# A change to a kernel

A Trainium2 kernel in raw Bass. Each change is traced through the code before it is run; then its result is given, and at the end why.

## The inputs

From the reference program:

~~~python
D_MODEL = 1024
BATCH = 1
SEQ = 512
DEPTH = 1
D_MIX = D_MODEL
ATTN_WIDTH = D_MIX // 2
SSM_WIDTH = D_MIX - ATTN_WIDTH
QK_NOPE_DIM = 128
QK_ROPE_DIM = 64
V_HEAD_DIM = 128
N_ATTN_HEADS = ATTN_WIDTH // V_HEAD_DIM
Q_RANK = D_MODEL // 4
KV_RANK = D_MODEL // 8
ROPE_THETA = 10000.0
Q_BLOCK = 128
SSM_GROUP_CH = 16
SSM_GROUPS = SSM_WIDTH // SSM_GROUP_CH
SSM_STATE = 64
DT_MIN = 1e-3
DT_MAX = 1e-1
EPS = 1e-6
SPLITS = (Q_RANK, KV_RANK, QK_ROPE_DIM, ATTN_WIDTH, SSM_WIDTH, SSM_WIDTH)
D_IN = sum(SPLITS)
DEPTH_2 = 2
HEAD_DIM = 64
N_NSA_HEADS = 8
N_NSA_KV = 2
NSA_GROUP = N_NSA_HEADS // N_NSA_KV
N_FOX_HEADS = 8
MIX_WIDTH = (N_NSA_HEADS + N_FOX_HEADS) * HEAD_DIM
N_BRANCH = 3
CMP_LEN = 32
CMP_STRIDE = 16
CMP_HIDDEN = 256
SEL_BLOCK = 64
SEL_TOPK = 16
WINDOW = 512
SEL_Q_BLOCK = 32
ROPE_THETA_2 = 500000.0
ROPE_DIMS = HEAD_DIM // 4
D_FF = 4 * D_MODEL
NORM_EPS = 1e-6
NEG_INF = -1e30
FORCED_SCORE = 1e4
NSA_Q_COLS = N_NSA_HEADS * HEAD_DIM
def setup_inputs(seed=0):
    out = dict(first_inputs(seed))
    for name, value in second_inputs(seed + 1).items():
        if name != "x":
            out[name + "_2"] = value
    return out
def setup_inputs(seed=0):
    import zlib
    import numpy as np
    out = dict(_drawn_inputs(seed))
    spreads = {}
    factors = {'s5_lam_re': 200.0,
     'b_glu': 8.0,
     'b_nsa_gate_2': 36.326,
     'cmp_pos_k_2': 8.0,
     'cmp_b1_k_2': 64.0,
     'cmp_b2_k_2': 200.0,
     'cmp_b1_v_2': 8.0,
     'cmp_b2_v_2': 6.528,
     's5_lam_im': 24.896,
     's5_log_dt': 26.168,
     's5_b_re': 34.376,
     's5_b_im': 34.432,
     's5_c_re': 34.008,
     's5_c_im': 34.472}
    for name, (base, spread) in spreads.items():
        noise = np.random.default_rng([zlib.crc32(name.encode()), seed]).standard_normal(out[name].shape)
        drawn = base * np.exp(spread * noise) if base else spread * noise
        out[name] = __import__('jax').numpy.asarray(drawn.astype(out[name].dtype))
    for name, factor in factors.items():
        out[name] = (out[name] * factor).astype(out[name].dtype)
    return out
~~~

## The kernel

This version passes the check below. Parts that the changes do not touch are left out, as marked.

~~~python
# ... lines 1 to 5 stand in the diff
F32 = mybir.dt.float32
I32 = mybir.dt.int32
ALU = mybir.AluOpType
ACT = mybir.ActivationFunctionType
AX_X = mybir.AxisListType.X
P = 128
SEQ = 512
# ... lines 13 to 19 left out
G, CH, ST = 32, 16, 64
L = 8
NC = SEQ // L
NQ, GQ = 4, 8
# ... lines 24 to 58 left out
def constants():
# ... lines 60 to 69 left out
    col = np.zeros((P, 8), np.float32)
    col[:, 0] = np.tile(inv1, 4)
    col[:, 1] = np.tile(np.repeat([-1.0, 1.0], 32), 2)
    col[:, 2] = np.repeat([-1.0, 1.0], ST)
    return {
        "c_ident": np.eye(P, dtype=np.float32), "c_tri": tri, "c_cmask": cmask.reshape(P, T * 32),
        "c_valid": valid, "c_cos2": c2, "c_sin2": s2, "c_col": col,
# ... lines 77 to 82 stand in the diff
    "pos_in bglu_in angle trig rope_tab rope_ps rope_done "
    "bc_in cT_ps cT b_bar m1 m1T_ps w1T m3 tap_ps taps toep st_ps st_sb turn_ps turned state y_ps y_sb yT_ps yp "
# ... lines 85 to 94 left out
DG = 2 * G
DQ = 2 * GQ
NK = L + 1
def one_units(a, unit, colblock, quad, t_blocks, sem):
# ... lines 99 to 106 left out
    pieces = []
    for k in range(2):
        pieces.append((("q", k * 768, H1, NOPE), w[k, :, :, 0:NOPE]))
        pieces.append((("q", k * 768 + 512, H1, ROPE1), w[k, :, :, NOPE:NOPE + ROPE1]))
    unit("uq", 4, pieces, sem.rq_ps, 2)
# ... lines 112 to 114 left out
def build(nc, a, out, first=True, second=True):
# ... lines 116 to 124 left out
        "mixT_ps mixT_act mixT_dve up_ps relu relu_sq down "
        "act_chain dve_chain pool_chain out_done").split()
# ... lines 127 to 133 stand in the diff
            return ctx.enter_context(nc.sbuf_tensor(name, [parts, *free], F32))
        ps = [ctx.enter_context(nc.psum_tensor(f"ps{b}", [P, 512], F32)) for b in range(8)]
# ... lines 136 to 138 left out
        ident, swap2 = sb("ident", P), sb("swap2", P)
# ... lines 140 to 155 left out
        BIGW = 28672
        BIG = sb("BIG", BIGW)
        def carve(at, *shape):
            n = int(np.prod(shape))
            assert at + n <= BIGW, (at, n)
            v = BIG[:, at:at + n]
# ... lines 162 to 187 left out
        R_NORM, R_B1, R_POS, R_B2K, R_BF = 19, 51, 59, 123, 125
        def t_blocks(w, n):
# ... lines 190 to 196 stand in the diff
            unit(name, 4, pieces, sema, value)
        if first:
            one_units(a, unit, colblock, quad, t_blocks, sem)
        B1 = int(first)
        if second:
            for l in range(DEPTH):
                w = a["w_in_2"][l]
                at = 0
                pieces = []
                for c, n in ((C_VS, P), (C_VW, P), (C_GATE, NGATE), (C_FF, 8)):
                    pieces.append(((at, n), t_blocks(w, (c, c + n))))
                    at += n
                pj = lambda n: NPJ * l + n + 1
                quad(f"n1_{l}", pieces, sem.proj, pj(3))
# ... lines 211 to 232 left out
        by_name, at, owner, loads = {}, 0, [None] * NS, [0] * NS
        for u in units:
# ... lines 235 to 241 stand in the diff
                owner[s] = u
            loads[u.slot] += 16 * len(u.pieces)
            u.landed = loads[u.slot]
            by_name[u.name] = u
            at += u.slots
        def slots(u):
            return WR[:, u.slot:u.slot + u.slots, :].rearrange("p s n -> p (s n)")
        def arrived(pe, name):
            u = by_name[name]
            pe.wait_ge(wring[u.slot], u.landed)
            return slots(u)
        def block_of(name, pe, width=P):
            return arrived(pe, name).rearrange("p (k c) -> p k c", c=width)
        def norm_squares(act, v, x_count):
            for t in range(T):
                act.wait_ge(*x_count(t))
                if v or t:
                    act.wait_ge(sem.sq, T * v + t)
                if v and t == 0:
                    act.wait_ge(sem.rstd, T * v)
                nc.scalar.activation(junk if v + V0 else BIG[:, 6144:6144 + D], X[:, t, :], ACT.Square, accum_out=ss[:, t:t + 1]).then_inc(sem.sq, 1)
        def norm_rstd(pool, v):
            for t in range(T):
# ... lines 265 to 267 left out
                pool_link(nc.gpsimd.tensor_scalar(ms[:, t:t + 1], ss[:, t:t + 1], 1.0 / D, EPS, ALU.mult, ALU.add))
# ... lines 269 to 274 left out
        def norm_transpose(pe, v, t):
            pe.wait_ge(sem.xn, T * v + t + 1)
            for half in range(2):
# ... lines 278 to 280 left out
                for k in range(4):
                    last = nc.tensor.transpose(ps[i % 4][:, P * k:P * k + P],
                                               xn[:, t % 2, 512 * half + P * k:512 * half + P * k + P], ident[:])
                last.then_inc(sem.xT, 1)
        def norm_evacuate(dve, v, t, chunked):
            g0 = R_PRE1 if chunked else R_NORM + 8 * (v + V0 - 1)
            for half in range(2):
# ... lines 288 to 290 left out
                if chunked:
# ... lines 292 to 295 left out
                else:
                    last = nc.vector.tensor_tensor(
                        HT[:, 4 * half:4 * half + 4, P * t:P * t + P],
                        ps[i % 4][:].rearrange("p (k n) -> p k n", k=4),
                        gain[:, :, None].to_broadcast([P, 4, P]), ALU.mult)
                last.then_inc(sem.hT, 1)
        def norm_dve(dve, v, chunked=False):
            norm_scale(dve, v, 0)
            norm_scale(dve, v, 1)
            for t in range(T):
                norm_evacuate(dve, v, t, chunked)
                if t + 2 < T:
                    norm_scale(dve, v, t + 2)
# ... lines 309 to 318 left out
        def post_factor(pool, w, tile_half):
            last_e = {tile_half(e)[0]: e for e in range(8)}
            for t in range(T):
# ... lines 322 to 324 left out
                pool_link(nc.gpsimd.tensor_tensor(pms[:, t:t + 1], pss[:, t, 0:1], pss[:, t, 1:2], ALU.add))
                pool_link(nc.gpsimd.tensor_scalar(pms[:, t:t + 1], pms[:, t:t + 1], 1.0 / D, EPS, ALU.mult, ALU.add))
                nc.gpsimd.tensor_tensor(prstd[:, t:t + 1], pms[:, t:t + 1], neghalf[:, 0:1], ALU.pow)\
                    .then_inc(sem.post_rstd, 1)
        def post_add(dve, w, tile_half):
            dve.wait_ge(sem.postgain_in, 16 * (w + 1))
            last_e = {tile_half(e)[0]: e for e in range(8)}
            def add(t):
                dve.wait_ge(sem.post_rstd, T * w + t + 1)
                dve.wait_ge(sem.post_y, 8 * w + last_e[t] + 1)
                nc.vector.scalar_tensor_tensor(X[:, t, :], Y[:, t, :], prstd[:, t:t + 1], X[:, t, :],
                                               ALU.mult, ALU.add).then_inc(sem.x_new, 1)
            waiting = []
            for e in range(8):
# ... lines 339 to 342 left out
                if e == last_e[t]:
                    waiting.append(t)
                if len(waiting) > 1:
                    add(waiting.pop(0))
            for t in waiting:
                add(t)
# ... lines 349 to 359 left out
        def dve_link(ins, eng=nc.vector):
            chains["dve"] += 1
            ins.then_inc(sem.dve_chain, 1)
            eng.wait_ge(sem.dve_chain, chains["dve"])
# ... lines 364 to 371 left out
        if first:
# ... lines 373 to 376 left out
            UT = carve(9216, G, NC)
            W1 = carve(11264, DQ, P)
# ... lines 379 to 385 stand in the diff
            SA, SV = carve(21888, DQ, NC), carve(22912, DQ, NC)
            B1_, B2_ = carve(23936, DQ, CH), carve(24192, DQ, CH)
            BB, BW = carve(24448, DQ, CH), carve(24704, DQ, CH)
            C1_, C2_ = carve(24960, 2, P), carve(25216, 2, P)
# ... lines 390 to 399 stand in the diff
            DK = BIG[0:CH, 28400:28528].rearrange("p (g n) -> p g n", g=GQ)
            DECAY = BIG[:, 28528:28592]
            zss, zms, zrs = BIG[:, 28592:28594], BIG[:, 28594:28596], BIG[:, 28596:28604].rearrange("p (t n) -> p t n", n=2)
            QN, KN = carve(8192, H1, SEQ), carve(10240, H1, SEQ)
            QR, V1 = carve(12288, 2, SEQ), carve(13312, T, WIDE)
            COS1, SIN1 = BIG[:, 15360:15872], BIG[:, 15872:16384]
# ... lines 406 to 408 left out
            GTMP, BGLU = carve(24576, 2, WIDE), BIG[:, 25600:26112]
            ANG, ROT = carve(26112, 2, SEQ), carve(27136, 2, SEQ)
# ... lines 411 to 417 stand in the diff
        def one_small():
            return [(col[:], a["c_col"]), (swap1[:], a["c_swap1"]), (turn[:], a["c_turn"])]
        def one_params_dma(act):
# ... lines 421 to 424 left out
            act.dma_start(LDT, a["s5_log_dt"].rearrange("a d g -> a (d g)").to_broadcast([P, DG])).then_inc(sem.par_in, 16)
            act.dma_start(DROW, a["s5_d"][0].rearrange("(g h) -> g h", h=CH)).then_inc(sem.par_in, 16)
        def one_bc_dma(act, q):
            if q:
                act.wait_ge(sem.b_bar, q)
                act.wait_ge(sem.cT_ps, q)
            gs_ = slice(GQ * q, GQ * q + GQ)
            for d in range(2):
                re, im = (a[n][0, d, gs_].rearrange("g p h -> p g h") for n in ("s5_b_re", "s5_b_im"))
                for dst, parts in ((B1_, (re, im)), (B2_, (im, re))):
                    for o in range(2):
                        act.dma_start(dst[ST * o:ST * o + ST, GQ * d:GQ * d + GQ, :], parts[o]).then_inc(sem.bc_in, 16)
                re, im = (a[n][0, d, gs_].rearrange("g h p -> (g h) p") for n in ("s5_c_re", "s5_c_im"))
                for order, parts in enumerate(((re, im), (im, re))):
                    for o in range(2):
                        act.dma_start(CN[:, 2 * order + d, ST * o:ST * o + ST], parts[o]).then_inc(sem.bc_in, 16)
        N_BC = 16 * 2 * 8
        def one_pe(pe):
            pe.wait_ge(sem.par_in, 16 * 6)
            for i in range(2):
                nc.tensor.transpose(ps[6][:, DG * i:DG * i + DG], LAM[:, i, :], ident[0:DG, 0:DG])
            nc.tensor.transpose(ps[6][0:CH, P:P + G], DROW, ident[0:G, 0:G]).then_inc(sem.par_ps, 1)
# ... lines 447 to 460 left out
            pe.wait_ge(sem.par, 1)
            for b in range(4):
                for g in range(8):
                    last = nc.tensor.transpose(ps[4 + b][:, NC * g:NC * g + NC], U8[:, 8 * b + g, :], ident[0:NC, 0:NC])
# ... lines 465 to 468 left out
            for m in range(T):
# ... lines 470 to 472 left out
                for k in range(4):
                    last = nc.tensor.transpose(ps[4 + m][:, P * k:P * k + P], ZN[:, m % 2, P * k:P * k + P], ident[:])
# ... lines 475 to 506 stand in the diff
                    lo = ps[4 + b][0:CH, P * j:P * j + P]
                    nc.tensor.matmul(lo, BB[:, GQ + g, :], M3[:, GQ + g, CH:NK * CH], start=True, stop=True)
                    nc.tensor.matmul(lo[:, P - CH:P], BB[:, g, :], M3[:, g, 0:CH], start=False, stop=True,
                                     skip_group_check=True)
# ... lines 511 to 544 stand in the diff
                    last = nc.tensor.transpose(ps[4 + b][0:NC, P * j:P * j + P], YS[:, NC * g:NC * g + NC], ident[:])
                last.then_inc(sem.yT_ps, 1)
        def glu_pe(pe):
            pe.wait_ge(sem.ge, 1)
            pe.wait_ge(sem.yp, 2 * NQ)
            pe.wait_ge(sem.y_sb, NQ)
            pe.wait_ge(sem.turned, 4 * NQ)
            for m in range(T):
                for k in range(4):
                    last = nc.tensor.transpose(ps[m][:, P * k:P * k + P], YG[:, m, P * k:P * k + P], ident[:])
# ... lines 555 to 561 left out
        def latent_pe(pe):
            wq = arrived(pe, "uq")
# ... lines 564 to 594 left out
        def attention_pe(pe):
# ... lines 596 to 600 left out
            for u in range(NU1 + 4):
                if u < NU1:
# ... lines 603 to 605 left out
                    tok = slice(P * m, P * m + P)
# ... lines 607 to 611 left out
                if 0 <= w < NU1:
# ... lines 613 to 615 left out
                    for b in range(T):
                        last = nc.tensor.transpose(ps[3 + w % 2][:, P * b:P * b + P], PR1[:, w % 2, P * b:P * b + P], ident[:])
# ... lines 618 to 644 left out
        TT2 = nc.vector.tensor_tensor
        TS = nc.vector.tensor_scalar
        def reduce_angle(x, t1, t2):
            dve_link(TS(t1, x, 1.0 / TWO_PI, ROUND, ALU.mult, ALU.add))
            dve_link(TS(t1, t1, ROUND, None, ALU.subtract))
            for part in (PI2_A, PI2_B, PI2_C):
                dve_link(nc.vector.scalar_tensor_tensor(x, t1, -part, x, ALU.mult, ALU.add))
            dve_link(TS(t1, x, PI_SAFE, -PI_SAFE, ALU.min, ALU.max))
            dve_link(TS(t2, t1, -1.0, None, ALU.mult))
            dve_link(TT2(t2, t2, t1, ALU.max))
            return TS(t2, t2, -1.0, float(np.float32(np.pi / 2)), ALU.mult, ALU.add)
        def cmul(out_c, out_s, ac, as_, bc, bs, t1, t2):
# ... lines 657 to 661 left out
            dve_link(TT2(out_s, out_s, t2, ALU.add))
        def one_params(dve):
            LR, LI, TH, ER, SN, CS_, DEN, T1, T2 = (PA[:, i, :] for i in range(9))
            UC, US, EA = PA[:, 9:18, :], PA[:, 18:27, :], PA[:, 27:36, :]
            dve.wait_ge(sem.par_ps, 1)
            TS(LR, ps[6][:, 0:DG], -1e-4, None, ALU.min)
            nc.vector.tensor_copy(LI, ps[6][:, DG:2 * DG])
            dve_link(nc.vector.tensor_copy(DT_, ps[6][0:CH, P:P + G]))
# ... lines 670 to 677 left out
            dve_link(TS(T1, T1, 1.0, None, ALU.subtract))
# ... lines 679 to 682 left out
            dve_link(TT2(CRE, CRE, T2, ALU.add))
# ... lines 684 to 686 left out
            dve_link(TT2(DEN, DEN, T1, ALU.add))
# ... lines 688 to 690 left out
            dve_link(TS(CIM, CIM, col[:, 2:3], None, ALU.mult))
# ... lines 692 to 696 left out
            while n < L:
                b = lambda v: v[:, n:n + 1, :].to_broadcast([P, n, DG])
                t1, t2 = TMP[:, 0:n * DG].rearrange("p (n g) -> p n g", g=DG), TMP[:, 512:512 + n * DG].rearrange("p (n g) -> p n g", g=DG)
# ... lines 700 to 706 left out
            for n in range(5):
                c, s = WP[:, 0, n, :], WP[:, 1, n, :]
                cmul(WP[:, 0, n + 1, :], WP[:, 1, n + 1, :], c, s, c, s, TMP[:, 0:DG], TMP[:, DG:2 * DG])
            nc.vector.tensor_copy(T1, T1).then_inc(sem.par, 1)
            dve.wait_ge(sem.par, 1)
        def by_group(v, q, d):
            return v[:, :, G * d + GQ * q:G * d + GQ * q + GQ].rearrange("p k g -> p g k")
        def s5_prepare(dve, q):
            def pg(v, width):
                w = v.rearrange("p (d g) -> p d g", d=2)[:, :, GQ * q:GQ * q + GQ]
                return w[:, :, :, None].to_broadcast([P, 2, GQ, width])
            four = lambda v: v.rearrange("p (d g) n -> p d g n", d=2)
            if q:
                dve.wait_ge(sem.state, 3 * q)
            nc.vector.memset(CC[:, :, 0:1], 1.0)
            dve_link(nc.vector.memset(SS_[:, :, 0:1], 0.0))
            for s in range(6):
                n = 2 ** s
                t = TMP[:, 0:DQ * n].rearrange("p (d g n) -> p d g n", d=2, n=n)
                t2 = four(SA)[:, :, :, 0:n]
# ... lines 727 to 730 left out
            if q:
                dve.wait_ge(sem.tap_ps, 2 * q)
# ... lines 733 to 737 left out
            dve_link(TT2(t2, pg(CIM, CH), four(B1_), ALU.mult))
            TT2(four(BB), four(BB), t, ALU.add)
# ... lines 740 to 746 stand in the diff
                t = TMP[:, 0:GQ * P].rearrange("p (g k n) -> p g k n", g=GQ, n=CH)
                ar = by_group(AR, q, d)[:, :, step][:, :, :, None].to_broadcast([P, GQ, L, CH])
                ai = by_group(AI, q, d)[:, :, step][:, :, :, None].to_broadcast([P, GQ, L, CH])
                bb = BB[:, GQ * d:GQ * d + GQ, None, :].to_broadcast([P, GQ, L, CH])
                bw = BW[:, GQ * d:GQ * d + GQ, None, :].to_broadcast([P, GQ, L, CH])
                TT2(m, ar, bb, ALU.mult)
                dve_link(TT2(t, ai, bw, ALU.mult))
                last = nc.vector.scalar_tensor_tensor(
                    M1[:, GQ * d:GQ * d + GQ, :].rearrange("p g n -> p (g n)"), TMP[:, 0:GQ * P], col[:, 2:3],
                    M1[:, GQ * d:GQ * d + GQ, :].rearrange("p g n -> p (g n)"), ALU.mult, ALU.add)
                if d == 0:
# ... lines 758 to 770 stand in the diff
                ar = by_group(AR, q, d)[:, :, step][:, :, :, None].to_broadcast([P, GQ, NK, CH])
                ai = by_group(AI, q, d)[:, :, step][:, :, :, None].to_broadcast([P, GQ, NK, CH])
                c1 = C1_[:, d, :].rearrange("p (g n) -> p g n", g=GQ)[:, :, None, :].to_broadcast([P, GQ, NK, CH])
                c2 = C2_[:, d, :].rearrange("p (g n) -> p g n", g=GQ)[:, :, None, :].to_broadcast([P, GQ, NK, CH])
                TT2(m, ar, c1, ALU.mult)
                dve_link(TT2(t, ai, c2, ALU.mult))
                last = TT2(m, m, t, ALU.add)
                if d == 0:
                    dve_link(last)
# ... lines 780 to 803 stand in the diff
                                                        SV[:, GQ * d + g, :], 0.0, ALU.mult, ALU.add)
                last.then_inc(sem.state, 1)
            for d in range(2):
                dve.wait_ge(sem.state, 3 * q + d + 1)
                dve.wait_ge(sem.turn_ps, 4 * q + d + 3)
                TT2(flat(SV, d), flat(CC, d), flat(SA, d), ALU.mult)
                dve_link(TT2(ps[2 + d][:], ps[2 + d][:], flat(SS_, d), ALU.mult))
# ... lines 811 to 816 stand in the diff
                for i in range(2):
                    c = CH * (GQ * q + 4 * b)
                    dst = YP[NC * i:NC * i + NC, :, c:c + 4 * CH].rearrange("p m (g n) -> p m g n", g=4)
# ... lines 820 to 827 stand in the diff
            for m in range(T):
                dve.wait_ge(sem.za_rstd, m + 1)
# ... lines 830 to 832 left out
                TS(z[:, 0:256], ps[m][:, 0:256], zrs[:, m, 0:1], None, ALU.mult)
                TS(z[:, 256:384], ps[m][:, 256:384], zrs[:, m, 1:2], None, ALU.mult)
                nc.vector.tensor_copy(z[:, 384:448], ps[m][:, 384:448])
                nc.vector.tensor_copy(z[:, 448:512], ps[m][:, 384:448]).then_inc(sem.zn, 1)
# ... lines 837 to 845 stand in the diff
            dve.wait_ge(sem.pos_in, 16)
            dve.wait_ge(sem.bglu_in, 16)
            ang = ANG[:, 0, :]
            dve_link(nc.vector.tensor_copy(ANG[:, 1, :].rearrange("p (i c) -> p i c", i=L), POS.rearrange("p (c i) -> p i c", i=L)))
            dve_link(TS(ang, ANG[:, 1, :], col[:, 0:1], None, ALU.mult))
            reduce_angle(ang, ROT[:, 0, :], ROT[:, 1, :]).then_inc(sem.angle, 1)
            dve.wait_ge(sem.trig, 2)
            TS(SIN1, SIN1, col[:, 1:2], None, ALU.mult).then_inc(sem.rope_tab, 1)
            dve.wait_ge(sem.rope_tab, 1)
            for m in range(T):
# ... lines 856 to 858 left out
                TT2(GTMP[:, m % 2, :], ps[4 + m][:], BGLU, ALU.add).then_inc(sem.glu_x, 1)
# ... lines 860 to 862 left out
            for r in range(3):
# ... lines 864 to 868 left out
                TT2(raw, ROT[:, r % 2, :], ps[b][:], ALU.add).then_inc(sem.rope_done, 1)
# ... lines 870 to 873 left out
            for u in range(NU1 + 4):
# ... lines 875 to 886 left out
                if z >= 0 and z % 4 == 3:
# ... lines 888 to 892 left out
                    for m in range(T):
                        last = TS(O1[:, m, P * h:P * h + P], ps[5 + h % 2][:, P * m:P * m + P], r[:, m:m + 1], None, ALU.mult)
# ... lines 895 to 904 left out
        def mix1_copy(dve, i, m, row, k0):
            dve.wait_ge(sem.m1ix_ps, i + 1)
            dst = HT[:, k0:k0 + 4, :].rearrange("p k (c i) -> p k i c", i=L)[:, :, 2 * m:2 * m + 2, :]
            for k in range(4):
                last = TS(dst[:, k, :, :], ps[i][:, P * k:P * k + P].rearrange("p (i c) -> p i c", i=2),
                          cols[:, row + k:row + k + 1], None, ALU.mult)
            last.then_inc(sem.m1ix, 1)
        def znT_copy(dve, m):
            dve.wait_ge(sem.znT_ps, m + 1)
            src = ps[4 + m][:].rearrange("p (k n) -> p k n", k=4)
            TT2(ZT[:, 0:3, P * m:P * m + P], src[:, 0:3, :], cols[:, R_QN:R_QN + 3, None].to_broadcast([P, 3, P]), ALU.mult)
# ... lines 916 to 918 left out
            TT2(YG[:, m, :], YG[:, m, :], GTMP[:, m % 2, :], ALU.mult).then_inc(sem.glu_y, 1)
# ... lines 920 to 925 stand in the diff
            act.wait_ge(sem.par_exp, 1)
            for k in range(NK):
                nc.scalar.activation(EA[:, k, :], ER, ACT.Exp, scale=float(k)).then_inc(sem.amp, 1)
# ... lines 929 to 937 stand in the diff
                    dst = U8[:, :, CH * (2 * m + i):CH * (2 * m + i) + CH]
                    last = nc.scalar.activation(dst, ps[m][NC * i:NC * i + NC, :].rearrange("p (g n) -> p g n", g=G), ACT.Copy)
# ... lines 940 to 943 left out
            for m in range(T):
# ... lines 945 to 947 left out
                act_link(nc.scalar.activation(JUNK_Z[:, 0:256], ps[m][:, 0:256], ACT.Square, accum_out=zss[:, 0:1]))
                nc.scalar.activation(JUNK_Z[:, 0:128], ps[m][:, 256:384], ACT.Square, accum_out=zss[:, 1:2]).then_inc(sem.za_sq, 1)
                if m < T - 1:
                    act.wait_ge(sem.za_sq, m + 1)
# ... lines 952 to 957 stand in the diff
                    if b == 0:
# ... lines 959 to 980 stand in the diff
            act.dma_start(POS, a["positions"].to_broadcast([P, SEQ])).then_inc(sem.pos_in, 16)
            act.dma_start(BGLU, a["b_glu"].to_broadcast([P, WIDE])).then_inc(sem.bglu_in, 16)
# ... lines 983 to 988 left out
            for h in range(H1):
                act.wait_ge(sem.qn_ps, h + 1)
                nc.scalar.activation(QN[:, h, :], ps[h][:], ACT.Copy, scale=-SCALE1).then_inc(sem.qn, 1)
            for r in range(2):
                act.wait_ge(sem.rq_ps, r + 1)
                nc.scalar.activation(QR[:, r, :], ps[4 + r][:], ACT.Copy, scale=-SCALE1).then_inc(sem.rq, 1)
            for h in range(H1):
                act.wait_ge(sem.kn_ps, h + 1)
                nc.scalar.activation(KN[:, h, :], ps[h][:], ACT.Copy).then_inc(sem.kn, 1)
            for m in range(T):
                act.wait_ge(sem.v1_ps, m + 1)
                nc.scalar.activation(V1[:, m, :], ps[m][:], ACT.Copy).then_inc(sem.v1, 1)
# ... lines 1001 to 1016 left out
        def one_pool(pool):
            norm_rstd(pool, 0)
            for m in range(T):
                pool.wait_ge(sem.za_sq, m + 1)
                pool_link(nc.gpsimd.tensor_scalar(zms[:, 0:1], zss[:, 0:1], 1.0 / Q_RANK, EPS, ALU.mult, ALU.add))
                pool_link(nc.gpsimd.tensor_scalar(zms[:, 1:2], zss[:, 1:2], 1.0 / KV_RANK, EPS, ALU.mult, ALU.add))
                nc.gpsimd.tensor_tensor(zrs[:, m, :], zms, neghalf[:, 0:2], ALU.pow).then_inc(sem.za_rstd, 1)
            for o in range(2):
                for m in range(T):
                    pool.wait_ge(sem.mixer_sq, T * o + m + 1)
                    pool_link(nc.gpsimd.tensor_scalar(ams[:, m:m + 1], ass[:, o, m:m + 1], 1.0 / WIDE, EPS, ALU.mult, ALU.add))
# ... lines 1028 to 1030 left out
        def q_of(kind, h, t):
            tok = slice(P * t, P * t + P)
# ... lines 1033 to 1342 left out
        def x_tile(i, t):
            n = B1 + i
            return (sem.x_new, T * (n - 1) + t + 1) if n else (x_in[t], 16)
        def two_dve(dve, l):
# ... lines 1347 to 1379 left out
            def cmp_softmax(t):
# ... lines 1381 to 1394 left out
                nc.vector.tensor_tensor(pv, pv, csum[:, :, None].to_broadcast([P, NH, 32]), ALU.mult).then_inc(sem.cs_p, 1)
# ... lines 1396 to 1416 left out
            nc.vector.tensor_tensor_scan(ffc[:], ones[0:8, 0:1].to_broadcast([8, SEQ]), ffz[:], 0.0, ALU.mult, ALU.add).then_inc(sem.ff_cum, 1)
# ... lines 1418 to 1432 left out
            for u in range(NU + 4):
                if u < NU:
# ... lines 1435 to 1441 left out
                    nc.vector.tensor_tensor_reduce(SM[:, u % 3, 0:w], ps[u % 3][:, 0:w], tri[:, SEQ - w:SEQ], 1.0,
                                                   3.0e38, ALU.add, ALU.min, mn[:, t:t + 1]).then_inc(sem.s_masked, 1)
# ... lines 1444 to 1451 left out
                if z >= 0 and z % 4 == 3:
# ... lines 1453 to 1461 left out
                    for t in range(T):
# ... lines 1463 to 1466 left out
                        else:
                            last = nc.vector.scalar_tensor_tensor(dst, src, r[:, t:t + 1], dst, ALU.mult, ALU.add)
# ... lines 1469 to 1472 left out
            norm_dve(dve, v + 1)
            post_add(dve, w0 + 1, MLP)
        def two_pool(pool, l):
# ... lines 1476 to 1482 left out
            for i in range(2):
                pool.wait_ge(sem.proj_sb, NPJ * l + 5 + i)
                r0 = R_POS + 32 * i + LP * l
                for g in range(KVG):
                    src = window(X2[i], g)
                    last = nc.gpsimd.tensor_tensor(E[i][:, :, NCMP * g:NCMP * g + NCMP], src,
                                                   cols[:, r0:r0 + LP, None].to_broadcast([P, LP, NCMP]), ALU.add)
# ... lines 1490 to 1521 left out
        for l in range(DEPTH):
            small += [(gbias[:, l, :], a["b_nsa_gate_2"][l:l + 1, :].to_broadcast([P, NGATE])),
                      (b2v[:, l, :], a["cmp_b2_v_2"][l:l + 1, :].to_broadcast([P, HD])),
# ... lines 1525 to 1530 left out
        block = ctx.enter_context(nc.Block())
        @block.sync
        def _(sp):
            for u in units:
                for s, n in u.free:
                    sp.wait_ge(s, n)
                for where, src in u.pieces:
                    dst = slots(u)
                    if where is not None:
                        width = 512 if u.slots == 4 else P
# ... lines 1541 to 1545 left out
                    elif len(src.shape) == 3:
                        dst = dst.rearrange("p (k c) -> p k c", c=src.shape[2])[:, 0:src.shape[1], :]
# ... lines 1548 to 1553 stand in the diff
            nc.gpsimd.memset(neghalf[:], -0.5).then_inc(sem.const_set, 1)
            nc.gpsimd.memset(rows[:], 0.0).then_inc(sem.wrows_zero, 1)
# ... lines 1556 to 1567 left out
        def _(act):
            act.dma_start(ident[:], a["c_ident"]).then_inc(sem.consts_in, 16)
# ... lines 1570 to 1583 left out
            def post_gain(w, src):
                if w:
                    act.wait_ge(sem.post_y, 8 * w)
                act.dma_start(postg[:], src.to_broadcast([P, D])).then_inc(sem.postgain_in, 16)
# ... lines 1588 to 1597 left out
        def _(pe):
            pe.wait_ge(sem.consts_in, 16)
            pe.wait_ge(sem.rows_in, N_ROWS)
            nc.tensor.transpose(ps[7][:, 0:ROWS], rows[:], ident[:]).then_inc(sem.cols_ps, 1)
# ... lines 1602 to 1626 left out
def kernel(**inputs):
    import numpy as _np
    import concourse.bacc as _bacc
    from concourse import mybir as _mybir
    from concourse.bass_utils import run_bass_kernel_spmd as _run
# ... lines 1632 to 1636 left out
    for name, value in given.items():
        arrays[f"in_{name}"] = value
        aps[name] = nc.dram_tensor(f"in_{name}", value.shape, _mybir.dt.from_np(value.dtype), kind="ExternalInput").ap()
# ... lines 1640 to 1643 left out
~~~

## The check

Each version is built for the chip and then run in the instruction-level simulator with its race detector on. The run must end, and the outputs must be finite and agree with the reference within bounds. A version can fail by a data race, a semaphore race, a deadlock, NaN or inf, wrong values, a read of memory that it has not written, or a refusal by the build. The simulator fills memory that was never written with NaN and refuses most reads of bytes that still belong to an earlier tile.

## Change 1, to the kernel above

~~~diff
--- before.py
+++ after.py
@@ -1,5 +1,5 @@
 from contextlib import ExitStack
-from types import SimpleNamespace
+from collections import namedtuple
 import numpy as np
 import concourse.bass as bass
 from concourse import mybir
@@ -77,6 +77,13 @@
         "c_swap2": swap_matrix(HD, HD // 8), "c_swap1": swap_matrix(ROPE1, ROPE1 // 2),
         "c_turn": swap_matrix(P, ST, -1.0),
     }
+class Unit:
+    def __init__(self, name, slots, pieces, used):
+        self.name, self.slots = name, slots
+        self.pieces = pieces
+        self.used = used
+        self.slot = self.landed = 0
+        self.free = []
 ONE_SEMS = (
     "par_in par_ps par dt_e par_exp par_trig amp "
     "u_ps u_sb uT_ps uT gs_ps gs za_ps za_sq za_rstd zn znT_ps znT ga_ps ga "
@@ -127,7 +134,7 @@
     if first:
         names += ONE_SEMS
     with ExitStack() as ctx:
-        sem = SimpleNamespace(**{n: ctx.enter_context(nc.semaphore("s_" + n)) for n in names})
+        sem = namedtuple("Semaphores", names)(*[ctx.enter_context(nc.semaphore("s_" + n)) for n in names])
         wring = [sem.wring0, sem.wring1, sem.wring2, sem.wring3, sem.wring4, sem.wring5, sem.wring6, sem.wring7]
         x_in = [sem.x_in0, sem.x_in1, sem.x_in2, sem.x_in3]
         def sb(name, *free, parts=P):
@@ -190,7 +197,7 @@
             return w.rearrange("(k p) c -> p k c", p=P)[:, :, n[0]:n[1]]
         units = []
         def unit(name, slots, pieces, sema, value):
-            units.append(SimpleNamespace(name=name, slots=slots, pieces=pieces, used=(sema, value)))
+            units.append(Unit(name, slots, pieces, (sema, value)))
         def colblock(name, w, c, n, sema, value):
             unit(name, 1, [((0, n), t_blocks(w, (c, c + n)))], sema, value)
         def quad(name, pieces, sema, value):
@@ -235,7 +242,6 @@
             if at % NS + u.slots > NS or (u.slots == 4 and at % 4):
                 at += (-at) % 4
             u.slot = at % NS
-            u.free = []
             for s in range(u.slot, u.slot + u.slots):
                 if owner[s] is not None and owner[s].used not in u.free:
                     u.free.append(owner[s].used)
@@ -379,7 +385,7 @@
             M3 = carve(13312, DQ, NK * CH)
             U8 = BIG[0:NC, 11264:11264 + G * P].rearrange("p (g n) -> p g n", g=G)
             M1 = carve(15616, DQ, L * CH)
-            KT = BIG[0:CH, 15616:15616 + GQ * 240].rearrange("p (g n) -> p g n", g=GQ)
+            KT = BIG[0:CH, 11264:11264 + GQ * 240].rearrange("p (g n) -> p g n", g=GQ)
             TMP = BIG[:, 17664:17664 + 1152]
             TT = carve(18816, GQ, P)
             CC, SS_ = carve(19840, DQ, NC), carve(20864, DQ, NC)
@@ -390,10 +396,10 @@
             CN = carve(25472, 4, P)
             AR, AI = carve(25984, NK, DG), carve(26560, NK, DG)
             WP = BIG[:, 27136:27136 + 2 * 6 * DG].rearrange("p (a n g) -> p a n g", a=2, n=6)
-            YS = BIG[:, 17664:17664 + 512]
+            YS = BIG[:, 8192:8192 + 512]
             LAM = BIG[0:DG, 27904:28160].rearrange("p (a n) -> p a n", a=2)
             DROW = BIG[0:G, 28160:28176]
-            PA = BIG[:, 13312:15616].rearrange("p (n g) -> p n g", g=DG)
+            PA = BIG[:, 19840:22144].rearrange("p (n g) -> p n g", g=DG)
             LDT = BIG[:, 28176:28240]
             CRE, CIM = BIG[:, 28240:28304], BIG[:, 28304:28368]
             DT_ = BIG[0:CH, 28368:28400]
@@ -411,7 +417,7 @@
             POS = BIG[:, 24576:25088].bitcast(I32)
             JUNK1 = BIG[:, 28160:28672]
             KRT = ZT[:, 3, :]
-            JUNK_Z = BIG[:, 17664:17664 + 256]
+            JUNK_Z = BIG[:, 6144:6144 + 256]
             col = sb("col", 8)
             swap1, turn = sb("swap1", P), sb("turn", P)
             ass, ams, ars = sb("ass", 2, T), sb("ams", T), sb("ars", 2, T)
@@ -475,32 +481,56 @@
                 last.then_inc(sem.znT_ps, 1)
             pe.wait_ge(sem.ga, T)
             pe.wait_ge(sem.znT, T)
+            s5_pe_front(pe, 0)
             for q in range(NQ):
-                s5_pe(pe, q)
+                s5_pe_states(pe, q)
+                s5_pe_outputs(pe, q)
+                if q + 1 < NQ:
+                    s5_pe_front(pe, q + 1)
+                s5_pe_turn(pe, q)
             glu_pe(pe)
             latent_pe(pe)
             attention_pe(pe)
             mix_pe(pe)
-        def s5_pe(pe, q):
+        def s5_pe_front(pe, q):
             pe.wait_ge(sem.bc_in, N_BC * (q + 1))
             if q:
-                pe.wait_ge(sem.yp, 2 * q)
+                pe.wait_ge(sem.taps, q)
             for j in range(4):
-                last = nc.tensor.transpose(ps[4][:, P * j:P * j + P], CN[:, j, :], ident[:])
+                last = nc.tensor.transpose(ps[7][:, P * j:P * j + P], CN[:, j, :], ident[:])
             last.then_inc(sem.cT_ps, 1)
             pe.wait_ge(sem.m1, q + 1)
             if q:
-                pe.wait_ge(sem.y_sb, q)
+                pe.wait_ge(sem.st_sb, 2 * q)
                 pe.wait_ge(sem.turned, 4 * q)
             for b in range(4):
                 for j in range(4):
                     last = nc.tensor.transpose(ps[b][:, P * j:P * j + P], M1[:, 4 * b + j, :], ident[:])
                 last.then_inc(sem.m1T_ps, 1)
+        def s5_pe_states(pe, q):
+            pe.wait_ge(sem.w1T, 4 * (q + 1))
+            for d in range(2):
+                for g in range(GQ):
+                    u = UT[:, GQ * q + g, :]
+                    last = nc.tensor.matmul(ps[d][:, NC * g:NC * g + NC], W1[:, GQ * d + g, :], u[:, ::-1] if d else u,
+                                            start=True, stop=True)
+                last.then_inc(sem.st_ps, 1)
+            def by_minus_i(r):
+                for d in range(2):
+                    if r == 0:
+                        pe.wait_ge(sem.st_sb, 2 * q + d + 1)
+                    else:
+                        pe.wait_ge(sem.state, 3 * q + d + 1)
+                        pe.wait_ge(sem.turned, 4 * q + d + 1)
+                    nc.tensor.matmul(ps[2 + d][:], turn[:], SA[:, GQ * d:GQ * d + GQ, :].rearrange("p g c -> p (g c)"),
+                                     start=True, stop=True).then_inc(sem.turn_ps, 1)
+            by_minus_i(0)
             pe.wait_ge(sem.m3, q + 1)
             pe.wait_ge(sem.cT, q + 1)
             pe.wait_ge(sem.b_bar, q + 1)
             if q:
-                pe.wait_ge(sem.taps, q)
+                pe.wait_ge(sem.yp, 2 * q)
+                pe.wait_ge(sem.y_sb, q)
             for b in range(2):
                 for j in range(4):
                     g = 4 * b + j
@@ -511,34 +541,20 @@
                     last = nc.tensor.matmul(ps[6 + b][0:CH, 112 * j:112 * j + 112], BB[:, g, :], M3[:, g, CH:L * CH],
                                             start=True, stop=True)
                 last.then_inc(sem.tap_ps, 1)
-            pe.wait_ge(sem.w1T, 4 * (q + 1))
-            for d in range(2):
-                for g in range(GQ):
-                    u = UT[:, GQ * q + g, :]
-                    last = nc.tensor.matmul(ps[d][:, NC * g:NC * g + NC], W1[:, GQ * d + g, :], u[:, ::-1] if d else u,
-                                            start=True, stop=True)
-                last.then_inc(sem.st_ps, 1)
-            for r in range(2):
-                for d in range(2):
-                    if r == 0:
-                        pe.wait_ge(sem.st_sb, 2 * q + d + 1)
-                    else:
-                        pe.wait_ge(sem.state, 3 * q + d + 1)
-                        pe.wait_ge(sem.turned, 4 * q + d + 1)
-                    nc.tensor.matmul(ps[2 + d][:], turn[:], SA[:, GQ * d:GQ * d + GQ, :].rearrange("p g c -> p (g c)"),
-                                     start=True, stop=True).then_inc(sem.turn_ps, 1)
+            by_minus_i(1)
+        def s5_pe_outputs(pe, q):
             pe.wait_ge(sem.toep, 128 * (q + 1))
             pe.wait_ge(sem.state, 3 * q + 3)
             for g in range(GQ):
-                y = ps[0][:, NC * g:NC * g + NC]
+                y = ps[6][:, NC * g:NC * g + NC]
                 nc.tensor.matmul(y, TT[:, g, :], UT[:, GQ * q + g, :], start=True, stop=True)
                 nc.tensor.matmul(y[:, 1:NC], M3[:, g, CH:NK * CH], SV[:, g, 0:NC - 1], start=False, stop=True,
                                  skip_group_check=True)
                 last = nc.tensor.matmul(y[:, 0:NC - 1], M3[:, GQ + g, 0:L * CH], SV[:, GQ + g, 0:NC - 1][:, ::-1],
                                         start=False, stop=True, skip_group_check=True)
             last.then_inc(sem.y_ps, 1)
+        def s5_pe_turn(pe, q):
             pe.wait_ge(sem.y_sb, q + 1)
-            pe.wait_ge(sem.taps, q + 1)
             for b in range(2):
                 for j in range(4):
                     g = 4 * b + j
@@ -740,7 +756,7 @@
             TT2(four(BW), four(BW), t2, ALU.subtract).then_inc(sem.b_bar, 1)
             dve.wait_ge(sem.b_bar, q + 1)
             if q:
-                dve.wait_ge(sem.toep, 128 * q)
+                dve.wait_ge(sem.m1T_ps, 4 * q)
             for d in range(2):
                 step = slice(L - 1, None, -1) if d == 0 else slice(0, L)
                 m = M1[:, GQ * d:GQ * d + GQ, :].rearrange("p g (k n) -> p g k n", n=CH)
@@ -758,13 +774,17 @@
                     dve_link(last)
             last.then_inc(sem.m1, 1)
             dve.wait_ge(sem.m1, q + 1)
+        def s5_turn_c(dve, q):
             dve.wait_ge(sem.cT_ps, q + 1)
-            TS(C1_.rearrange("p a n -> p (a n)"), ps[4][:, 0:256], col[:, 2:3], -1.0, ALU.mult, ALU.mult)
-            TS(C2_.rearrange("p a n -> p (a n)"), ps[4][:, 256:512], -1.0, None, ALU.mult).then_inc(sem.cT, 1)
+            TS(C1_.rearrange("p a n -> p (a n)"), ps[7][:, 0:256], col[:, 2:3], -1.0, ALU.mult, ALU.mult)
+            TS(C2_.rearrange("p a n -> p (a n)"), ps[7][:, 256:512], -1.0, None, ALU.mult).then_inc(sem.cT, 1)
             dve.wait_ge(sem.cT, q + 1)
+        def s5_taps_basis(dve, q):
             if q:
                 dve.wait_ge(sem.y_ps, q)
             for d in range(2):
+                if q and d:
+                    s5_outputs(dve, q - 1)
                 step = slice(0, NK) if d == 0 else slice(NK - 1, None, -1)
                 m = M3[:, GQ * d:GQ * d + GQ, :].rearrange("p g (k n) -> p g k n", n=CH)
                 t = TMP[:, 0:GQ * NK * CH].rearrange("p (g k n) -> p g k n", g=GQ, n=CH)
@@ -780,24 +800,26 @@
             last.then_inc(sem.m3, 1)
             dve.wait_ge(sem.m3, q + 1)
         def s5_main(dve, q):
-            for b in range(2):
-                dve.wait_ge(sem.tap_ps, 2 * q + b + 1)
-                r = slice(4 * b, 4 * b + 4)
-                if b == 0:
-                    dve.wait_ge(sem.m1T_ps, 4 * (q + 1))
-                nc.vector.tensor_copy(KT[:, r, 0:P], ps[4 + b][0:CH, :].rearrange("p (g n) -> p g n", g=4))
-                dve_link(nc.vector.tensor_copy(KT[:, r, P:P + 112], ps[6 + b][0:CH, 0:448].rearrange("p (g n) -> p g n", g=4)))
-            dve_link(TT2(DK, ident[0:CH, None, 0:CH].to_broadcast([CH, GQ, CH]),
-                         DT_[:, GQ * q:GQ * q + GQ, None].to_broadcast([CH, GQ, CH]), ALU.mult))
-            TT2(KT[:, :, P - CH:P], KT[:, :, P - CH:P], DK, ALU.add).then_inc(sem.taps, 1)
             flat = lambda v, d: v[:, GQ * d:GQ * d + GQ, :].rearrange("p g c -> p (g c)")
-            for d in range(2):
+            def turn_back(d):
                 dve.wait_ge(sem.st_sb, 2 * q + d + 1)
                 TT2(flat(SV, d), flat(CC, d), flat(SA, d), ALU.mult)
                 dve.wait_ge(sem.turn_ps, 4 * q + d + 1)
                 dve_link(TT2(ps[2 + d][:], ps[2 + d][:], flat(SS_, d), ALU.mult))
                 TT2(flat(SV, d), flat(SV, d), ps[2 + d][:], ALU.add).then_inc(sem.turned, 1)
                 dve.wait_ge(sem.turned, 4 * q + d + 1)
+            turn_back(0)
+            for b in range(2):
+                dve.wait_ge(sem.tap_ps, 2 * q + b + 1)
+                r = slice(4 * b, 4 * b + 4)
+                nc.vector.tensor_copy(KT[:, r, 0:P], ps[4 + b][0:CH, :].rearrange("p (g n) -> p g n", g=4))
+                dve_link(nc.vector.tensor_copy(KT[:, r, P:P + 112], ps[6 + b][0:CH, 0:448].rearrange("p (g n) -> p g n", g=4)))
+            dve_link(TT2(DK, ident[0:CH, None, 0:CH].to_broadcast([CH, GQ, CH]),
+                         DT_[:, GQ * q:GQ * q + GQ, None].to_broadcast([CH, GQ, CH]), ALU.mult))
+            TT2(KT[:, :, P - CH:P], KT[:, :, P - CH:P], DK, ALU.add).then_inc(sem.taps, 1)
+            for d in range(2):
+                if d:
+                    turn_back(1)
                 for g in range(GQ):
                     dg = G * d + GQ * q + g
                     last = nc.vector.tensor_tensor_scan(SA[:, GQ * d + g, :], DECAY[:, dg:dg + 1].to_broadcast([P, NC]),
@@ -811,6 +833,7 @@
                 TT2(flat(SV, d), flat(SV, d), ps[2 + d][:], ALU.subtract).then_inc(sem.turned, 1)
                 dve.wait_ge(sem.turned, 4 * q + d + 3)
             nc.vector.tensor_copy(DK[:, 0, 0:1], DK[:, 0, 0:1]).then_inc(sem.state, 1)
+        def s5_outputs(dve, q):
             for b in range(2):
                 dve.wait_ge(sem.yT_ps, 2 * q + b + 1)
                 src = ps[4 + b][0:NC, :].rearrange("p (g m i n) -> p i m g n", g=4, m=T, i=2)
@@ -820,8 +843,9 @@
                     last = nc.vector.tensor_copy(dst, src[:, i, :, :, :])
                 last.then_inc(sem.yp, 1)
         def one_dve(dve):
+            norm_dve(dve, 0, chunked=True)
             one_params(dve)
-            norm_dve(dve, 0, chunked=True)
+            s5_prepare(dve, 0)
             for b in range(4):
                 dve.wait_ge(sem.uT_ps, b + 1)
                 nc.vector.tensor_copy(UT[:, 8 * b:8 * b + 8, :], ps[4 + b][:].rearrange("p (g c) -> p g c", g=8)).then_inc(sem.uT, 1)
@@ -837,9 +861,15 @@
                 if m >= 1:
                     znT_copy(dve, m - 1)
             znT_copy(dve, T - 1)
+            s5_turn_c(dve, 0)
+            s5_taps_basis(dve, 0)
             for q in range(NQ):
-                s5_prepare(dve, q)
                 s5_main(dve, q)
+                if q + 1 < NQ:
+                    s5_prepare(dve, q + 1)
+                    s5_turn_c(dve, q + 1)
+                    s5_taps_basis(dve, q + 1)
+            s5_outputs(dve, NQ - 1)
             for m in range(T):
                 dve.wait_ge(sem.geT_ps, m + 1)
                 nc.vector.tensor_copy(GT_[:, :, P * m:P * m + P], ps[m][:].rearrange("p (k n) -> p k n", k=4)).then_inc(sem.geT, 1)
@@ -920,6 +950,7 @@
         def one_act(act, post_gain):
             one_params_dma(act)
             one_bc_dma(act, 0)
+            norm_squares(act, 0, lambda t: x_tile(-1, t))
             act.wait_ge(sem.par_in, 16 * 6)
             nc.scalar.activation(LDT, LDT, ACT.Exp).then_inc(sem.dt_e, 1)
             EA, CS_, SN, T1, T2, ER = PA[:, 27:36, :], PA[:, 5, :], PA[:, 4, :], PA[:, 7, :], PA[:, 8, :], PA[:, 3, :]
@@ -929,9 +960,7 @@
             act.wait_ge(sem.par_exp, 2)
             nc.scalar.activation(SN, T1, ACT.Sin).then_inc(sem.par_trig, 1)
             nc.scalar.activation(CS_, T2, ACT.Sin).then_inc(sem.par_trig, 1)
-            norm_squares(act, 0, lambda t: x_tile(-1, t))
             post_gain(0, a["post_norm_g"])
-            act.wait_ge(sem.par, 1)
             for m in range(T):
                 act.wait_ge(sem.u_ps, m + 1)
                 for i in range(2):
@@ -952,6 +981,9 @@
             for m in range(T):
                 act.wait_ge(sem.ga_ps, m + 1)
                 nc.scalar.activation(GA[:, m, :], ps[m][:], ACT.Silu).then_inc(sem.ga, 1)
+            def turn_outputs(q):
+                act.wait_ge(sem.y_ps, q + 1)
+                nc.scalar.activation(YS, ps[6][:], ACT.Copy).then_inc(sem.y_sb, 1)
             for q in range(NQ):
                 for b in range(4):
                     act.wait_ge(sem.m1T_ps, 4 * q + b + 1)
@@ -959,22 +991,22 @@
                         act.wait_ge(sem.uT_ps, 4)
                         if q:
                             act.wait_ge(sem.st_ps, 2 * q)
+                            act.wait_ge(sem.toep, 128 * q)
                     nc.scalar.activation(W1[:, 4 * b:4 * b + 4, :], ps[b][:].rearrange("p (g n) -> p g n", g=4), ACT.Copy)\
                         .then_inc(sem.w1T, 1)
+                if q:
+                    turn_outputs(q - 1)
+                for d in range(2):
+                    act.wait_ge(sem.st_ps, 2 * q + d + 1)
+                    nc.scalar.activation(SA[:, GQ * d:GQ * d + GQ, :], ps[d][:].rearrange("p (g c) -> p g c", g=GQ), ACT.Copy)\
+                        .then_inc(sem.st_sb, 1)
                 act.wait_ge(sem.taps, q + 1)
                 if q:
                     act.wait_ge(sem.y_ps, q)
                 for i in range(L):
                     c = CH * (L - 1 - i)
                     act.dma_start(TT[CH * i:CH * i + CH, :, :], KT[:, :, c:c + P]).then_inc(sem.toep, 16)
-                if q + 1 < NQ:
-                    one_bc_dma(act, q + 1)
-                for d in range(2):
-                    act.wait_ge(sem.st_ps, 2 * q + d + 1)
-                    nc.scalar.activation(SA[:, GQ * d:GQ * d + GQ, :], ps[d][:].rearrange("p (g c) -> p g c", g=GQ), ACT.Copy)\
-                        .then_inc(sem.st_sb, 1)
-                act.wait_ge(sem.y_ps, q + 1)
-                nc.scalar.activation(YS, ps[0][:], ACT.Copy).then_inc(sem.y_sb, 1)
+            turn_outputs(NQ - 1)
             act.wait_ge(sem.yp, 2 * NQ)
             nc.scalar.activation(YG, YP, ACT.Gelu_apprx_tanh).then_inc(sem.ge, 1)
             act.wait_ge(sem.state, 3 * NQ)
@@ -1548,6 +1580,9 @@
                     else:
                         dst = dst[:, 0:src.shape[1]]
                     sp.dma_start(dst, src).then_inc(wring[u.slot], 16)
+                if u.name == "uq":
+                    for q in range(1, NQ):
+                        one_bc_dma(sp, q)
             sp.wait_ge(sem.out_done, 16 * T)
         @block.gpsimd
         def _(pool):
~~~

### Trace

1. Hunks in diff order.
 - `SimpleNamespace` gives way to `namedtuple`; a `Unit` class holds `free`, `slot`, `landed`.
 - KT moves from 15616 to 11264, YS from 17664 to 8192, PA from 13312 to 19840, JUNK_Z from 17664 to 6144.
 - PE: `s5_pe` splits into front, states, outputs and turn. cT moves from bank 4 to bank 7, y from bank 0 to bank 6.
 - DVE: prepare, turn_c, taps_basis, main and outputs are pipelined across q; norm and `s5_prepare(0)` come earlier.
 - ACT: norm squares come first, `par` wait dropped, `turn_outputs` lags one q, a `toep` wait added.
 - SP: `one_bc_dma` for q=1..3 after unit "uq".

2. Names. Every `units.append` printed builds `Unit`; pieces, used, slot, landed and free all exist before use. `namedtuple` needs distinct identifiers; the printed names are such, and the hidden ones were already reached as `sem.x`. Nothing printed repeats.

3. Does KT now collide? KT covers 11264..13184 on partitions 0:16; W1 is 11264..13312. KT(q) is written after `tap_ps` 2q+1. PE issues the taps after the W1 matmuls of both d, and the Trainium skill's TensorE page says matmuls complete in program order, so W1(q) is already read. In the other direction, W1(q+1) is written by ACT after `act.wait_ge(sem.toep, 128 * q)` in the new trip, when the KT DMAs have landed. KT(1) over the DMAs of KT(0): tap(1) follows outputs(0), which waited `toep` 128. Closed, so the removed `toep` wait before M1 is not needed; M1 is guarded by `m1T_ps` 4q instead.

4. PA is 36·64 = 2304 wide: 19840..22144, over CC, SS_ and the first 256 of SA. `s5_prepare(0)` memsets CC after one_params ended with `dve.wait_ge(sem.par, 1)`, so the DVE work is drained. ACT's amp and trig results feed one_params before that. SA is not written by ACT until `st_ps`. U8 (11264..15360, 64 partitions) no longer touches PA, so dropping ACT's `par` wait leaves U8 clean; PE still waits `par` before overwriting bank 6 with uT. M3 at 13312 is written after DVE waited `uT_ps` 4. Closed.

5. YS and JUNK_Z. YS 8192..8704 sits below UT (9216); JUNK_Z sits where the first norm's junk sat, and both are written by ACT. The carves below 9216 are left out, so their owners cannot be named. YS reuse itself: y_ps q+2 follows turn(q) on PE, so a new YS comes after its transposes. No printed line shows a conflict.

6. Start-up order. ACT does squares, then waits `par_in`; DVE does norm_dve, then one_params; PE transposes LAM into bank 6, norm uses banks i%4. ACT's `par_exp` wait needs DVE past norm, which needs the squares already issued. No cycle. DVE's `s5_prepare(0)` needs only bc 0, issued first on ACT.

7. Trip q=0. front(0): bc_in 256, cT in bank 7 (freed by `znT` T), m1 1, banks 0-3 (freed by `ga` T), m1T 4. ACT writes W1, w1T 4. States write banks 0,1; st_ps 2; ACT writes SA, st_sb 2; turn_ps 1,2 in banks 2,3. Taps wait m3 1, cT 1, b_bar 1 and need no `turned`. DVE: turn_back(0) gives turned 1, KT, taps 1, scan state 1, turn_back(1) gives turned 2, state 2. PE by_minus_i(1) needs state 1/turned 1, then state 2/turned 2; turn_ps 3,4. DVE reaches turned 4, state 3. Outputs wait toep 128 and write bank 6, whose taps were already copied. Counts meet.

8. Trip q=1. Prepare(1) waits state 3, tap_ps 2, m1T 4; m1 2. Could its scratch in SA hurt? PE's last SA read gave turn_ps 4, already awaited; ACT's next SA write follows st_ps 3, behind m1 2. front(1): taps 1, bc_in 512, st_sb 2, turned 4; m1T 8. ACT: W1, then turn_outputs(0), y_sb 1. PE turn(0) follows front(1), so no cycle; yT_ps 2. taps_basis(1): M3 forward after y_ps 1, then outputs(0) on yT_ps, yp 2, then m3 2. Tap(1) waits yp 2 and y_sb 1, freeing banks 4, 5 and 6; cT 2 frees bank 7. SV is rewritten only after y_ps 1. TT(1) DMAs wait y_ps 1.

9. Last trip. No front(4), so turn(3) has no `taps` wait of its own; outputs(3) waited `toep` 512, whose DMAs followed `taps` 4. Outputs(3) runs after the loop; yp 8. glu_pe still waits yp 8, y_sb 4, turned 16.

10. y in bank 6: each g opens with `start=True`, clearing bits bank-wide, and finishes its two accumulations before the next g. The PSUM page's hazard of two open groups does not arise.

11. SP. Each call adds 16 DMAs, 256. Set q waits b_bar q and cT_ps q, both after every waiter of the previous bc_in level, so no wait is filled by a later set, and B1_, B2_ and CN are read out first. Could SP stall? Set 3 needs prepare(2), which uses no weights loaded later. "uq" must be reached before bc 1: eight slots, four per unit, so its free waits look two such units back. The units ahead of it are partly left out; nothing printed makes one wait on glu. Units behind uq are used only after the mixer.

12. Every printed overlap and count closes. The riskiest access is KT inside W1, held by `act.wait_ge(sem.toep, 128 * q)`; next is SP blocking on b_bar. The forecast is that the version passes, with remaining doubt in the unprinted carves and units.

Verdict before the run: it passes the check (chance of passing: 82 in 100).

### Result

The version passed the check.

## Why change 1 passed

A near version deadlocked:

~~~text
DeadlockException: Deadlock detected!
simulate(): machine quiescent with 35 timeline(s) still parked — deadlock:
  core 0 I-1172: parked on SemWait { wait: SyncWait { sync_type: semaphore, id: 213, ant_name: Some("s_m1T_ps"), wait_mode: sem_ge_imm, wait_value: Some(5), wait_reg: None }, receive_overhead_ns: 4 }
  core 0 I-3111: parked on SemWait { wait: SyncWait { sync_type: semaphore, id: 225, ant_name: Some("s_y_sb"), wait_mode: sem_ge_imm, wait_value: Some(1), wait_reg: None }, receive_overhead_ns: 29 }
[cut]
~~~

From that version to this one:

~~~diff
--- before.py
+++ after.py
@@ -488,4 +488,5 @@
                 if q + 1 < NQ:
                     s5_pe_front(pe, q + 1)
+                s5_pe_turn(pe, q)
             glu_pe(pe)
             latent_pe(pe)
@@ -553,4 +554,5 @@
                                         start=False, stop=True, skip_group_check=True)
             last.then_inc(sem.y_ps, 1)
+        def s5_pe_turn(pe, q):
             pe.wait_ge(sem.y_sb, q + 1)
             for b in range(2):
~~~

The easiest place to break is the new lag between PE and ACT. In trip q=1 ACT first waits `act.wait_ge(sem.m1T_ps, 4 * q + b + 1)`, that is 5 for b=0, and only after the W1 copies calls `turn_outputs(q - 1)`, which raises `y_sb` to 1. PE must therefore issue the M1 transposes of `s5_pe_front(pe, 1)` before it waits for `y_sb` 1.

The added call `s5_pe_turn(pe, q)`, placed after `s5_pe_front(pe, q + 1)`, and the new `def s5_pe_turn` give that order. In the near version those two lines are absent, so `pe.wait_ge(sem.y_sb, q + 1)` is still the tail of `s5_pe_outputs` and comes before the next front. Its message shows the two ends of the cycle: one instruction parked on `s_m1T_ps` for 5, another on `s_y_sb` for 1. The message names no engine; the code puts ACT on the first wait and PE, likely, on the second.

The rule comes from the code: each engine runs its stream in order, so a wait must not stand ahead of the increment that its partner needs first.

The moved KT is held separately: ACT waits `toep` 128·q before it refills W1, and the tap matmuls follow the W1 matmuls on PE.

On a chip. No chip run of this version is shown, and a pass in the simulator leaves that open.

The trace in hindsight. The forecast was right. Step 8 decided it: "PE turn(0) follows front(1), so no cycle", after listing ACT's order of W1 and then `turn_outputs(0)`. That is exactly the order whose absence parked the near version. One sentence of step 5 is false: it says that the carves below 9216 are left out and their owners cannot be named, but `QN` is printed as `carve(8192, H1, SEQ)` and lies over the new YS. It does no harm, because ACT fills QN only behind `act.wait_ge(sem.qn_ps, h + 1)`, after the mixer is done with YS. The recount agrees: KT ends at 13184, PA at 22144, each `one_bc_dma` adds 256, and `y_sb` ends at 4.

Steps 5 and 11 rested partly on left-out lines: the other carves below 9216 and the units ahead of "uq". The passing run settles both for the simulator: no conflict showed there, and SP did not stall. Step 12 called KT inside W1 the riskiest access and did not single out the y_sb order, though step 8 had closed it.

To carry over. When one engine's hand-back is moved a trip later in a software pipeline, run both engines' streams for the second trip and check that the partner issues what the delayed engine waits for before it waits on the hand-back.
